# A change to a kernel

A Trainium2 kernel in Tile. Each change is traced through the code before it is run; then its result is given, and at the end why.

## The inputs

From the reference program:

~~~python
D_MODEL = 1024
BATCH = 1
SEQ = 2048
DEPTH = 1
EPS = 1e-6
HG_HEADS = 8
HG_DK = 128
HG_DV = 128
HG_KW = HG_HEADS * HG_DK
HG_WIDTH = HG_HEADS * HG_DV
HG_CHUNK = 64
M2_HEADDIM = 64
M2_WIDTH = D_MODEL
M2_HEADS = M2_WIDTH // M2_HEADDIM
M2_GROUPS = 2
M2_STATE = 128
M2_CONV = 4
M2_CHUNK = 128
M2_CONV_DIM = M2_WIDTH + 2 * M2_GROUPS * M2_STATE
MIX_WIDTH = HG_WIDTH + M2_WIDTH
IN_COLS = 2 * HG_KW + 2 * HG_WIDTH + M2_WIDTH + M2_CONV_DIM + M2_HEADS
kernel_name = "hymba_style_hgrn2_mamba2_hybrid"
_first_inputs = setup_inputs
_narrow_inputs = setup_inputs
~~~

The reference program's inputs, by name, type and shape:

~~~text
x: float32 [1, 2048, 1024]
norm_w: float32 [1, 1024]
w_in: float32 [1, 1024, 6672]
hg_lb_logits: float32 [2, 1024]
hg_norm_w: float32 [1, 1024]
m2_conv_w: float32 [1, 4, 1536]
m2_conv_b: float32 [1, 1536]
m2_dt_bias: float32 [1, 16]
m2_a_log: float32 [1, 16]
m2_d_skip: float32 [1, 16]
m2_norm_w: float32 [1, 1024]
w_out: float32 [1, 2048, 1024]
final_norm_w: float32 [1024]
~~~

## The kernel

This version passes the check below. Parts that the changes do not touch are left out, as marked.

~~~python
from contextlib import ExitStack
import concourse.bass as bass
import concourse.tile as tile
from concourse import mybir
from concourse._compat import with_exitstack
F32 = mybir.dt.float32
F32R = mybir.dt.float32r
I32 = mybir.dt.int32
AF = mybir.ActivationFunctionType
ALU = mybir.AluOpType
AX = mybir.AxisListType
PSUM = bass.MemoryType.PSUM
DRAM = bass.MemoryType.DRAM
P = 128
D = 1024
KT = D // P
S = 2048
TB = 512
NTB = S // TB
WIN = 128
NW = TB // WIN
HG = 8
M2H = 16
# ... lines 24 to 31 stand in the diff
    nc = tc.nc
    V, A, G, T = nc.vector, nc.scalar, nc.gpsimd, nc.tensor
    cp = ctx.enter_context(tc.tile_pool(name="cp", bufs=1))
    wp = ctx.enter_context(tc.tile_pool(name="wp", bufs=2))
    dp = ctx.enter_context(tc.tile_pool(name="dp", bufs=1, space=DRAM))
    pj = ctx.enter_context(tc.tile_pool(name="pj", bufs=2, space=PSUM))
    px = ctx.enter_context(tc.tile_pool(name="px", bufs=6, space=PSUM))
    def bank(name):
        return px.tile([P, TB], F32, tag="mx", name=name)
# ... lines 41 to 60 left out
    rsk = rows[32:48].rearrange("(c h) -> h c", h=2)
    mhalf = cp.tile([P, 1], F32, name="mhalf")
    G.memset(mhalf, -0.5)
# ... lines 64 to 82 stand in the diff
            state["next"] += 1
        return wtiles[i]
    def rstd_cols(r, ss, n):
        G.tensor_scalar(r, ss, 1.0 / n, EPS, ALU.mult, ALU.add)
        G.tensor_tensor(r, r, mhalf.broadcast_to([P, r.shape[-1]]), op=ALU.pow)
    def ss_cols(acc, ps, k=0, n=1):
        nw = acc.shape[-1] // P
        for w in range(nw):
            T.matmul(ps[:, 2 * w:2 * w + 2], lhsT=acc[:, w * P:(w + 1) * P], rhs=ones[:, 0:2],
                     start=(k == 0 and w == 0), stop=(k == n - 1 and w == nw - 1))
        return ps[:, 0:2 * nw].rearrange("p (w r) -> p w r", r=2)[:, :, 0]
    def sum_rows(acc, ps, k=0, n=1):
        T.matmul(ps, lhsT=ones, rhs=acc, start=(k == 0), stop=(k == n - 1))
    def rstd_rows(r, ps, n):
        A.activation(r, ps, AF.Sqrt, scale=1.0 / n, bias=epst)
# ... lines 98 to 104 stand in the diff
    md32 = cp.tile([P, 32], F32, name="md32")
    V.tensor_add(md32, ident[:, 0:32], ident[:, 32:64])
    for i in (2, 3):
# ... lines 108 to 110 left out
    for b in (2, 8):
        nb = 32 // b
        bm = cp.tile([P, nb], F32, name=f"bm{b}")
        V.tensor_reduce(bm, md32.rearrange("p (k r) -> p k r", r=b), axis=AX.X, op=ALU.add)
        bm4 = bm.rearrange("p (g j) -> p g j", j=4)
        m = cp.tile([P, nb // 4, 6, b], F32, name=f"mask{b}")
        for slot, blk in enumerate((0, 1, 2, 1, 0, 0)):
            V.tensor_copy(m[:, :, slot, :], bm4[:, :, blk].unsqueeze(2).broadcast_to([P, nb // 4, b]))
# ... lines 119 to 124 left out
    def lower_bounds():
        V.tensor_tensor(lmx, lbl[:, :, 0], lbl[:, :, 1], op=ALU.max)
        for r in range(2):
            V.tensor_tensor(le[:, :, r], lbl[:, :, r], lmx, op=ALU.subtract)
        A.activation(le, le, AF.Exp)
        V.tensor_tensor(lmx, le[:, :, 0], le[:, :, 1], op=ALU.add)
        V.reciprocal(lmx, lmx)
        V.tensor_tensor(lb, le[:, :, 0], lmx, op=ALU.mult)
        V.tensor_scalar(oml, lb, -1.0, 1.0, ALU.mult, ALU.add)
        A.activation(warm, le[:, 0, 0:1], AF.Sigmoid)
    atts = []
    for i in range(2):
        att = cp.tile([P, NW, P], F32, name=f"att{i}")
        V.memset(att, 0.0)
        atts.append(att)
    hgS = cp.tile([P, HG, P], F32, name="hgS")
    m2S = cp.tile([P, 8, P], F32, name="m2S")
    V.memset(hgS, 0.0)
    hist = cp.tile([P, 12, 3], F32, name="hist")
    V.memset(hist, 0.0)
    rstg = cp.tile([P, NTB, 2, NW], F32, name="rstg")
    V.memset(rstg, 1.0)
    rsx = cp.tile([P, NTB, NW], F32, name="rsx")
    wd = cp.tile([P, KT, 32], F32R, name="wd")
    wdr = cp.tile([P, KT, 16], F32, name="wdr")
    sel = cp.tile([32, 16], F32, name="sel")
    def m2_consts():
        G.memset(m2S, 0.0)
        nc.gpsimd.dma_start(rw, rows.partition_broadcast(P))
        for i in range(2):
            nc.gpsimd.dma_start(dsk[64 * i:64 * i + 64, :], rsk[i].partition_broadcast(64))
# ... lines 156 to 159 left out
    mix_d = [[dp.tile([P, TB], F32, name=f"mixd{e}_{t}") for t in range(NTB)] for e in range(16)]
    rg_d = [dp.tile([32, P], F32, name=f"rgd{t}") for t in range(2)]
    cs_d = [dp.tile([NW * M2H, P], F32, name=f"csd{t}") for t in range(NTB)]
    mid = ExitStack()
# ... lines 164 to 173 stand in the diff
        m = 1
        for z in shape:
            m *= z
        t = t[:, 0:m]
        if len(shape) == 1:
            return t
        names = "abcd"[:len(shape)]
# ... lines 181 to 193 stand in the diff
        V.tensor_copy(r, ssv)
        rstd_cols(r, r, D)
    raw_rs = {}
# ... lines 197 to 206 stand in the diff
                A.activation(sq, xs[k], AF.Square)
            V.scalar_tensor_tensor(hl[:, k, :], xs[k], nw[:, k:k + 1], hh[:, k, :].bitcast(F32),
                                   op0=ALU.mult, op1=ALU.subtract)
            if k:
                V.tensor_add(acc, acc, sq)
# ... lines 212 to 219 stand in the diff
        if tb not in raw_rs:
# ... lines 221 to 265 stand in the diff
            for k in range(2):
                kk = 2 * c + k
                V.scalar_tensor_tensor(xk[k], xk[k], nw[:, kk:kk + 1], rs, op0=ALU.mult, op1=ALU.mult)
# ... lines 269 to 275 stand in the diff
        if ps is None:
            ps = pj.tile([P, TB], F32, tag="pj", name=name)
        n = 0
        for a, b in ((wh, hh), (wl, hh), (wh, hl)):
            for k in range(KT):
                state["mm"] = T.matmul(ps, lhsT=a[:, k, :], rhs=b[:, k, :], start=(n == 0), stop=(n == 23))
                n += 1
        return ps
    def transpose4(dst_ps, src):
        for w in range(NW):
            T.transpose(dst_ps[:, w * P:(w + 1) * P], src[:, w * P:(w + 1) * P], ident)
    n64 = NW * M2H
    def dt_unit(tb, r):
        def p0():
            hh, hl = hts[tb]
            ps = pj.tile([P, TB], F32, tag="pj", name=f"dt{tb}")
            for n in range(2 * KT):
                T.matmul(ps[0:32, :], lhsT=wd[:, n % KT, :], rhs=(hh, hl)[n // KT][:, n % KT, :],
                         start=(n == 0), stop=(n == 2 * KT - 1))
            r["dT"] = slot("t3", [TB], f"dT{tb}")
            A.copy(r["dT"][0:32, :], ps[0:32, :])
        def st(nm, bufs=1):
            return mp.tile([P, NW, M2H], F32, tag=nm, bufs=bufs, name=f"{nm}{tb}")
        def m0():
            dT = r["dT"]
            pn = bank(f"dtn{tb}")
# ... lines 302 to 304 left out
            bc = lambda a: a.unsqueeze(1).broadcast_to([P, NW, M2H])
            xd, s_, s2, pl = st("xd"), st("ds"), st("ds2"), st("dpl")
            ua = mp.tile([P, NW + 1, M2H], F32, tag="du", bufs=1, name=f"du{tb}")
            u = ua[:, 0:NW, :]
            dt = st("dt", 2)
            V.tensor_tensor(xd, pn[:, :n64].rearrange("p (w h) -> p w h", h=M2H), bc(dtb), op=ALU.add)
# ... lines 311 to 313 left out
            A.activation(ua, ua, AF.Exp)
            V.tensor_scalar(s_, u, 2.0, None, ALU.add)
# ... lines 316 to 318 left out
            V.tensor_scalar(pl, s2, 2.0 / 17, 2.0 / 15, ALU.mult, ALU.add)
            for c in (13, 11, 9, 7, 5, 3, 1):
                V.tensor_tensor(pl, pl, s2, op=ALU.mult)
                V.tensor_scalar(pl, pl, 2.0 / c, None, ALU.add)
            V.tensor_tensor(pl, pl, s_, op=ALU.mult)
            V.scalar_tensor_tensor(dt, xd, 0.0, pl, op0=ALU.max, op1=ALU.add)
            a = st("xd")
            V.scalar_tensor_tensor(a, dt, -1.0, bc(ua[:, NW, :]), op0=ALU.mult, op1=ALU.mult)
            r["dt"], r["a"] = dt, a
        def m1():
            dt = r["dt"]
            pc = bank(f"cs{tb}")
# ... lines 331 to 333 left out
            cs, ecl, dec = st("cs", 2), st("ecl", 2), st("dec", 2)
            pcv = pc[:, 0:2 * n64].rearrange("p (z w h) -> p z w h", z=2, h=M2H)
            V.tensor_copy(cs, pcv[:, 0])
            V.tensor_tensor(dec, pcv[:, 1], cs, op=ALU.subtract)
            A.activation(ecl, pcv[:, 1], AF.Exp)
            A.activation(dec, dec, AF.Exp)
            V.tensor_tensor(dec, dec, dt, op=ALU.mult)
            pt = bank(f"cst{tb}")
            T.transpose(pt[0:n64, 0:P], cs.rearrange("p w h -> p (w h)"), ident)
            cst = mp.tile([n64, P], F32, tag="cst", bufs=1, name=f"cst{tb}")
# ... lines 344 to 350 stand in the diff
        G.tensor_copy(u[:, 0:3], hist[:, c, :])
        G.tensor_copy(hist[:, c, :], u[:, TB:TB + 3])
        A.activation(dst, u[:, 3:], AF.Identity, bias=cb_[:, c:c + 1], scale=cw[:, c, 3:4])
        for j in (2, 1, 0):
            V.scalar_tensor_tensor(dst, u[:, j:j + TB], cw[:, c, j:j + 1], dst, op0=ALU.mult, op1=ALU.add)
        A.activation(u[:, 3:], dst, AF.Sigmoid)
        G.tensor_tensor(dst, dst, u[:, 3:], op=ALU.mult)
# ... lines 358 to 373 stand in the diff
        def m1():
            BT, CT = r["BT"], r["CT"]
            Bn, cbT = r["BC"][:, 0], r["BC"][:, 1]
            pc = bank(f"cb{nm}")
            for w in range(NW):
                sl = slice(w * P, (w + 1) * P)
                T.matmul(pc[:, sl], lhsT=BT[:, sl], rhs=CT[:, sl], start=True, stop=True)
            V.tensor_tensor(cbT, pc.rearrange("p (w t) -> p w t", w=NW),
# ... lines 382 to 472 stand in the diff
                G.tensor_tensor(sq["acc"], sq["acc"], t, op=ALU.add)
        def m3():
            ssv = ss_cols(sq["acc"], bank(f"mss{nm}"))
# ... lines 476 to 489 stand in the diff
                n = 0
                for a, b in ((hh, 0), (hh, 1), (hl, 0)):
                    for k in range(KT):
# ... lines 493 to 496 left out
            dst = rec[tb].rearrange("p w h e -> p w (h e)")
            if tb in raw_rs:
                for j in range(2):
                    w = 2 * i + j
                    A.activation(dst[:, w, :], ps[:, 256 * j:256 * j + 256], AF.Copy, scale=rsx[:, tb, w:w + 1])
# ... lines 502 to 513 stand in the diff
            A.activation(f, ps, AF.Sigmoid)
            if ps is not f:
                A.activation(k, ps, AF.Sigmoid, scale=-1.0)
            V.tensor_scalar(f, f, oml[:, hd:hd + 1], lb[:, hd:hd + 1], ALU.mult, ALU.add)
            V.tensor_scalar(k, k, oml[:, hd:hd + 1], None, ALU.mult)
            r["f"], r["k"] = f, k
        def pq():
# ... lines 521 to 533 stand in the diff
            k = r["k"]
            for w in range(NW):
                for j in range(4):
# ... lines 537 to 539 left out
        def m0():
# ... lines 541 to 543 left out
            qr = mvA[:, :, 0:32].rearrange("p w (g r) -> p w g r", r=2)
            qe, qo = qr[:, :, :, 0], qr[:, :, :, 1]
            qfo = mvA[:, :, 32:48]
# ... lines 547 to 553 stand in the diff
                V.tensor_tensor(mb16[:, :, :, 0:4, jj], g4(src), g4(fe), op=ALU.mult)
            r["tot"] = tot = mp.tile([P, 256], F32, tag="tot2", bufs=1, name=f"tot2_{nm}")
            f2 = f.rearrange("p (g r) -> p g r", r=2)
# ... lines 557 to 561 left out
            V.tensor_tensor(atq, pA[:, :, 0:32], md32.unsqueeze(1).broadcast_to([P, NW, 32]), op=ALU.mult)
            V.copy_predicated(atq.rearrange("p w (g r) -> p w g r", r=2)[:, :, :, 1],
                              maskPi.unsqueeze(1).broadcast_to([P, NW, 16]), pA[:, :, 32:48])
        def level(b):
# ... lines 566 to 570 left out
            tb_ = lambda j, n: tt[:, :, j].unsqueeze(2).broadcast_to([P, ng, n])
            V.tensor_tensor(mb[:, :, 4, :], mb[:, :, 3, :], tb_(2, b), op=ALU.mult)
            V.tensor_tensor(mb[:, :, 5:7, :], mb[:, :, 2:5:2, :],
                            tt[:, :, 1].unsqueeze(2).unsqueeze(3).broadcast_to([P, ng, 2, b]), op=ALU.mult)
# ... lines 575 to 581 stand in the diff
                A.copy(nx[:, :, :, 0, :], src[:, :, :, 0, :])
                V.tensor_tensor(nx[:, :, :, 1, :], src[:, :, :, 1, :],
                                t0.unsqueeze(3).broadcast_to([P, 16, 4, 2]), op=ALU.mult)
                V.tensor_tensor(nx[:, :, :, 2:4, :].rearrange("p g s j r -> p g s (j r)"),
# ... lines 586 to 592 stand in the diff
                V.tensor_tensor(nx[:, :, 2:4, :].rearrange("p g j r -> p g (j r)"),
                                mb[:, :, 5:7, :].rearrange("p g j r -> p g (j r)"), tb_(0, 16), op=ALU.mult)
            V.tensor_tensor(tt[:, :, 2], tt[:, :, 2], tt[:, :, 3], op=ALU.mult)
            V.tensor_tensor(tt[:, :, 1], tt[:, :, 1], tt[:, :, 2], op=ALU.mult)
            nt = mp.tile([P, ng], F32, tag=f"tot{4 * b}", bufs=1, name=f"tot{4 * b}_{nm}")
            V.tensor_tensor(nt, tt[:, :, 0], tt[:, :, 1], op=ALU.mult)
            kv = k.rearrange("p (g j r) -> p g j r", j=4, r=b)[:, :, 0:3, :]
            V.tensor_tensor(kv, kv, tt[:, :, 1:4].unsqueeze(3).broadcast_to([P, ng, 3, b]), op=ALU.mult)
# ... lines 601 to 603 left out
            for s0, s1, j0 in ((0, 3, 1), (3, 4, 3), (4, 6, 2)):
                n = s1 - s0
                mkk = masks[b][:, :, s0:s1, :].rearrange("p g s r -> p g (s r)")
                V.copy_predicated(
                    av[:, :, :, j0:j0 + n, :].rearrange("p w g s r -> p w g (s r)"),
                    mkk.unsqueeze(1).broadcast_to([P, NW, gq, n * b]),
                    pv5[:, :, :, s0:s1, :].rearrange("p w g s r -> p w g (s r)"))
        def m1():
# ... lines 612 to 619 stand in the diff
        def m3():
            tot, k, qa, att = r["tot"], r["k"], r["qa"], r["att"]
            ph = bank(f"H{nm}")
            ph2 = ph[:, 0:64].rearrange("p (y c) -> p y c", y=2)
            for w in range(NW):
                for i in range(2):
                    o, p0 = w * P + 64 * i, 64 * (w % 2) + 32 * i
                    T.matmul(ph2[p0:p0 + 32, w // 2, :], lhsT=k[:, o:o + 32], rhs=qa[:, o + 32:o + 64],
                             start=True, stop=True)
            t32 = tot.rearrange("p (g j) -> p g j", j=2)
            q32 = qa.rearrange("p (g j r) -> p g j r", j=2, r=32)
            k32 = k.rearrange("p (g j r) -> p g j r", j=2, r=32)
            b32 = lambda j: t32[:, :, j].unsqueeze(2).broadcast_to([P, 8, 32])
# ... lines 633 to 636 left out
            for a in range(2):
                for i in range(2):
                    A.copy(att[64 * i:64 * i + 32, a::2, 64 * i + 32:64 * i + 64],
                           ph2[64 * a + 32 * i:64 * a + 32 * i + 32, :, :])
        def m4():
            k, qa, att, t64 = r["k"], r["qa"], r["att"], r["t64"]
            ph = bank(f"G{nm}")
            ph2 = ph[:, 0:128].rearrange("p (y c) -> p y c", y=2)
            for w in range(NW):
                o, p0 = w * P, 64 * (w % 2)
                T.matmul(ph2[p0:p0 + 64, w // 2, :], lhsT=k[:, o:o + 64], rhs=qa[:, o + 64:o + 128],
                         start=True, stop=True)
            t64v = t64.rearrange("p (g j) -> p g j", j=2)
            q64 = qa.rearrange("p (g j r) -> p g j r", j=2, r=64)
            k64 = k.rearrange("p (g j r) -> p g j r", j=2, r=64)
            b64 = lambda j: t64v[:, :, j].unsqueeze(2).broadcast_to([P, NW, 64])
            V.tensor_tensor(k64[:, :, 0, :], k64[:, :, 0, :], b64(1), op=ALU.mult)
            V.tensor_tensor(q64[:, :, 1, :], q64[:, :, 1, :], b64(0), op=ALU.mult)
            r["tw"] = tw = mp.tile([P, NW], F32, tag="totw", bufs=1, name=f"totw_{nm}")
            V.tensor_tensor(tw, t64v[:, :, 0], t64v[:, :, 1], op=ALU.mult)
            for a in range(2):
                A.copy(att[0:64, a::2, 64:128], ph2[64 * a:64 * a + 64, :, :])
# ... lines 659 to 681 stand in the diff
            po = bank(f"o{nm}")
            for w in range(NW):
# ... lines 684 to 690 stand in the diff
            rr = mp.tile([P, NW], F32, tag="hr", bufs=2, name=f"hr{nm}")
            rstd_cols(rr, ss, P)
# ... lines 693 to 698 stand in the diff
            transpose4(poT, r["on"])
            V.scalar_tensor_tensor(sg, poT, hgn[:, hd:hd + 1], sg, op0=ALU.mult, op1=ALU.mult)
            nc.sync.dma_start(mix_d[hd][tb], sg)
        return [pf, pq, pg], list(zip(DUES, (m0, m1, m2, m3, m4, mk, m5, m6, m7)))
    pend = []
    count = {"p": 0}
    def flush(upto):
        while pend and pend[0][0] <= upto:
            pend.pop(0)[1]()
    def plan(stages, base, newest=False):
        pend.extend((base + due, m, -base if newest else base - (1 << 20)) for due, m in stages)
        pend.sort(key=lambda z: (z[0], z[2]))
# ... lines 711 to 714 left out
    def run(unit, hooks={}, newest=False):
        ps, ms = unit
        plan(ms, count["p"], newest)
        for i, p in enumerate(ps):
# ... lines 719 to 790 stand in the diff
            T.transpose(pt[0:32, 0:P], rstg.rearrange("p a g w -> p (a g w)"), ident)
            rgs = mp.tile([32, P], F32, tag="cst", bufs=1, name=f"rgs{half}")
# ... lines 793 to 828 stand in the diff
        raw = wp.tile([P, KT, P], F32, tag="raw", bufs=3, name=f"wor{e}")
        nc.sync.dma_start(raw, wout[e])
        hi = pool.tile([P, KT, P], F32R, tag="wh", bufs=bufs, name=f"woh{e}")
        lo = pool.tile([P, KT, P], F32R, tag="wl", bufs=bufs, name=f"wol{e}")
        A.copy(hi, raw)
        V.tensor_sub(lo, raw, hi.bitcast(F32))
        wos[e] = (hi, lo)
    mixes, rgbs, xos = {}, {}, {}
    HB = TB // 2
    blocks = [(tb, 0, TB) for tb in range(NTB - 1)] + [(NTB - 1, 0, HB), (NTB - 1, HB, HB)]
    LAST = len(blocks) - 1
    def mix_get(bl, e, lo=V):
        tb, c0, n = blocks[bl]
        cs_ = slice(c0, c0 + n)
        if bl == 0 and e < 4 and bl not in xos:
            mr = wp.tile([P, 2, TB], F32, tag="raw", bufs=3, name=f"mr{bl}_{e}")
        else:
            mr = o1.tile([P, 2, TB], F32, tag="mr", bufs=2, name=f"mr{bl}_{e}")
        for i in range(2):
            nc.sync.dma_start(mr[:, i, 0:n], mix_d[e + i][tb][:, cs_])
        if e >= 8:
            if e in (8, 12) and c0 == 0:
                rgb = o1.tile([P, NW, P], F32, tag="rgb", bufs=2, name=f"rgb{tb}_{e}")
                r0 = (tb * 2 + (e - 8) // 4) * NW
                nc.sync.dma_start(rgb, rg_d[tb // 2][r0:r0 + NW, :].partition_broadcast(P))
# ... lines 854 to 857 left out
        mh = wp.tile([P, 2, TB], F32R, tag="wh", bufs=5, name=f"mh{bl}_{e}")
        ml = wp.tile([P, 2, TB], F32R, tag="wl", bufs=5, name=f"ml{bl}_{e}")
        A.copy(mh[:, :, 0:n], mr[:, :, 0:n])
        lo.tensor_tensor(ml[:, :, 0:n], mr[:, :, 0:n], mh[:, :, 0:n].bitcast(F32), op=ALU.subtract)
        for i in range(2):
            mixes[bl, e + i] = (mh[:, i, 0:n], ml[:, i, 0:n])
    def out_mm(bl, e, ds_):
        wh, wl = wos[e]
        mh, ml = mixes[bl, e]
        for d in ds_:
            for n, (a, b) in enumerate(((wh, mh), (wl, mh), (wh, ml))):
                T.matmul(pss[d], lhsT=a[:, d, :], rhs=b, start=(e == 0 and n == 0), stop=(e == 15 and n == 2))
    def acc_bank(bl, d):
        ps = pj.tile([P, TB], F32, tag="pj", name=f"po{bl}_{d}") if d < 2 else bank(f"po{bl}_{d}")
# ... lines 872 to 888 left out
    def finish_a(bl):
        n = blocks[bl][2]
        sum_rows(accs[bl], bks[bl])
        rs = op.tile([P, TB], F32, tag="ors", bufs=1, name=f"ors{bl}")[:, 0:n]
        rstd_rows(rs, bks[bl], D)
        accs[bl] = rs
    def finish_b(bl):
        tb, c0, n = blocks[bl]
        rs, xo = accs[bl], xos[bl]
# ... lines 898 to 901 left out
    for bl, (tb, c0, n) in enumerate(blocks):
# ... lines 903 to 926 left out
        for d in range(KT):
# ... lines 928 to 931 left out
            sq = wp.tile([P, 2, TB], F32, tag="raw", bufs=3, name=f"osq{bl}_{d}")[:, 0, 0:n]
            A.activation(sq, xo[:, d, :], AF.Square)
            V.tensor_add(accs[bl], accs[bl], sq)
    ps = pss[0]
    for d in range(KT):
        V.tensor_tensor(xo[:, d, :], pss[d], xo[:, d, :], op=ALU.add)
        sq = wp.tile([P, 2, TB], F32, tag="raw", bufs=3, name=f"osqz_{d}")[:, 0, 0:HB]
# ... lines 939 to 946 left out
    rs = op.tile([P, TB], F32, tag="ors", bufs=1, name="orsz")[:, 0:HB]
    A.copy(rs, ps)
    for eng, q, d0, d1 in ((V, nc.sync, 0, 3), (G, nc.scalar, 6, 8), (V, nc.scalar, 3, 6)):
        src = rs if eng is G else ps
# ... lines 951 to 953 left out
def kernel(x, norm_w, w_in, hg_lb_logits, hg_norm_w, m2_conv_w, m2_conv_b, m2_dt_bias,
# ... lines 955 to 960 left out
    xT = c(x[0].reshape(NTB, TB, KT, P).transpose(0, 3, 2, 1))
# ... lines 962 to 980 left out
    args = [nc.dram_tensor(n, a.shape, mybir.dt.from_np(a.dtype), kind="ExternalInput").ap()
            for n, a in arrays.items()]
    args.append(nc.dram_tensor("outT", (NTB, P, KT, TB), F32, kind="ExternalOutput").ap())
# ... lines 984 to 988 left out
~~~

## The check

Each version is built for the chip and then run in the instruction-level simulator with its race detector on. The run must end, and the outputs must be finite and agree with the reference within bounds. A version can fail by a data race, a semaphore race, a deadlock, NaN or inf, wrong values, a read of memory that it has not written, or a refusal by the build. The simulator fills memory that was never written with NaN and refuses most reads of bytes that still belong to an earlier tile. Tile gives a tile its slot at its first write; tiles of one tag take their slots in the order in which the code first writes them, while other ready work may be reordered; a deadlock over slots is found when the kernel is built. The race detector takes semaphore waits and drains, with what follows from them, as order. Queue order serves between TensorE's matmuls and transposes, except in the row-tile case below; on another engine it does not order a compute instruction's write after an earlier compute instruction's read, whatever the distance. It also counts as data races, when nothing orders them, two engines on one PSUM bank and 32-partition quadrant, reads included; two matmuls from different row tiles of one tiling mode into one bank and quadrant; and two Pool instructions in which different Q7 cores both read or both write the same 16 partitions, the cores being counted from each operand's start partition. A wait on an engine's compute instruction covers its earlier compute instructions. Most reads of SBUF or PSUM bytes last written under another tensor's name are refused, padding included.

## Change 1, to the kernel above

~~~diff
--- before.py
+++ after.py
@@ -24,8 +24,10 @@
 EPS = 1e-6
 NCT = 52
 PRE = 3
-MDUES = (3, 5, 6)
-M0DUES = (4, 5, 6)
+NS = 15
+NB = 7
+MDUES = (1, 3, 4, 6, 7)
+M0DUES = (1, 4, 5, 7, 8)
 DUES = (3, 4, 5, 6, 7, 8, 9, 10, 11)
 @with_exitstack
 def hybrid_layer(ctx, tc, xT, wt, wdt, wout, small, rows, out):
@@ -64,19 +66,33 @@
     epst = cp.tile([P, 1], F32, name="epst")
     G.memset(epst, EPS)
     worder = []
-    wpos = {}
     wtiles = {}
-    state = {"next": 0, "att": 0, "k": 0}
+    state = {"next": 0, "mm": None}
+    whd = [dp.tile([P, KT, P], F32, name=f"whd{c}") for c in range(NCT)]
+    wld = [dp.tile([P, KT, P], F32, name=f"wld{c}") for c in range(NCT)]
+    unsaved = []
+    def w_save(keep):
+        while len(unsaved) > keep:
+            c, hi, lo = unsaved.pop(0)
+            nc.sync.dma_start(whd[c], hi.bitcast(F32))
+            nc.sync.dma_start(wld[c], lo.bitcast(F32))
     def w_emit(i, eng=nc.sync):
-        c = worder[i]
-        raw = wp.tile([P, KT, P], F32, tag="raw", bufs=3, name=f"wr{i}")
+        tb, c = worder[i]
         hi = wp.tile([P, KT, P], F32R, tag="wh", bufs=5, name=f"wh{i}")
         lo = wp.tile([P, KT, P], F32R, tag="wl", bufs=5, name=f"wl{i}")
+        wtiles[i] = (hi, lo)
+        if tb:
+            w_save(0)
+            nc.sync.dma_start(hi.bitcast(F32), whd[c])
+            state["wdma"] = nc.sync.dma_start(lo.bitcast(F32), wld[c])
+            return
+        raw = wp.tile([P, KT, P], F32, tag="raw", bufs=3, name=f"wr{i}")
         for z in ([slice(0, 2), slice(2, 8)] if i == 0 else [slice(0, 8)]):
             state["wdma"] = eng.dma_start(raw[:, z], wt[c][:, z])
             A.copy(hi[:, z], raw[:, z])
             (G if i in (1, 2) or c >= 32 else V).tensor_tensor(lo[:, z], raw[:, z], hi[:, z].bitcast(F32), op=ALU.subtract)
-        wtiles[i] = (hi, lo)
+        unsaved.append((c, hi, lo))
+        w_save(1)
     def w_get(i):
         while state["next"] < min(len(worder), i + PRE):
             w_emit(state["next"])
@@ -98,7 +114,8 @@
         V.reciprocal(r, r)
     def bcast_cols(r, pool, ps, name):
         n = r.shape[-1]
-        dg = pool.tile([P, NW, P], F32, tag="dg", bufs=1, name=f"dg_{name}")
+        dg = wp.tile([P, KT, P], F32, tag="raw", bufs=3, name=f"dg_{name}") if pool is None else pool.tile(
+            [P, NW, P], F32, tag="dg", bufs=1, name=f"dg_{name}")
         for w in range(n):
             V.tensor_scalar(dg[:, w, :], ident, r[:, w:w + 1], None, ALU.mult)
         T.matmul(ps, lhsT=ones, rhs=dg[:, 0:n, :].rearrange("p w t -> p (w t)"), start=True, stop=True)
@@ -164,10 +181,7 @@
     mp = mid.enter_context(tc.tile_pool(name="mp", bufs=2, side="right"))
     hstack = ExitStack()
     hp = hstack.enter_context(tc.tile_pool(name="hp", bufs=2))
-    KB2 = 512
-    SLOTS = {"t1": (KB2, 2), "t2": (KB2, 2), "t3": (768, 2), "t4": (KB2, 3), "t5": (KB2, 2), "t6": (KB2, 1),
-             "t7": (KB2, 1), "t8": (KB2, 1), "t9": (KB2, 2), "ta": (KB2, 2), "mb2": (896, 1), "mb8": (896, 1),
-             "csb": (1024, 2), "BC": (1024, 2), "ecsT": (KB2, 2)}
+    SLOTS = {"s": (512, NS), "b": (1024, NB), "t3": (768, 2)}
     def slot(tag, shape, name):
         n, bufs = SLOTS[tag]
         t = mp.tile([P, n], F32, tag=tag, bufs=bufs, name=name)
@@ -181,13 +195,13 @@
         return t.rearrange(f"p ({' '.join(names)}) -> p {' '.join(names)}",
                            **{c: v for c, v in zip(names[1:], shape[1:])})
     hts = {}
-    def first_load(tb, tags):
+    def first_load(tb):
         xs = []
-        for tag in tags:
-            k, n = len(xs), SLOTS[tag][0] // TB
-            t = slot(tag, [n, TB], f"x{tb}_{k}")
-            nc.sync.dma_start(t, xT[tb, :, k:k + n, :])
-            xs += [t[:, i, :] for i in range(n)]
+        for c in range(4):
+            t = slot("b", [2, TB], f"x{tb}_{c}")
+            for i in range(2):
+                nc.sync.dma_start(t[:, i, :], xT[tb, :, 2 * c + i, :])
+                xs.append(t[:, i, :])
         return xs
     def x_rstd(tb, ssv):
         r = rsx[:, tb, :]
@@ -197,10 +211,10 @@
     def prep_raw(tb, xs):
         hh = hp.tile([P, KT, TB], F32R, tag="hh", name=f"hr{tb}")
         hl = hp.tile([P, KT, TB], F32R, tag="hl", name=f"lr{tb}")
-        acc = hp.tile([P, TB], F32, tag="pacc", bufs=1, name=f"pacc{tb}")
+        acc = slot("s", [TB], f"pacc{tb}")
         for k in range(KT):
             done = A.activation(hh[:, k, :], xs[k], AF.Copy, scale=nw[:, k:k + 1])
-            sq = acc if k == 0 else slot(("t9", "mb2", "mb8")[k % 3], [TB], f"sq{tb}_{k}")
+            sq = acc if k == 0 else slot("s", [TB], f"sq{tb}_{k}")
             if k < 4:
                 G.tensor_tensor(sq, xs[k], xs[k], op=ALU.mult)
             else:
@@ -212,8 +226,8 @@
         hts[tb] = (hh, hl)
         x_rstd(tb, ss_cols(acc, bank(f"ss{tb}")))
         ps = bank(f"hb{tb}")
-        bcast_cols(rsx[:, tb, :], hp, ps, f"hr{tb}")
-        raw_rs[tb] = slot("ta", [TB], f"rawrs{tb}")
+        bcast_cols(rsx[:, tb, :], None, ps, f"hr{tb}")
+        raw_rs[tb] = slot("s", [TB], f"rawrs{tb}")
         A.copy(raw_rs[tb], ps)
         return done.ins
     def scaled(tb, ps, dst):
@@ -221,45 +235,39 @@
             return ps
         V.tensor_tensor(dst, ps, raw_rs[tb], op=ALU.mult)
         return dst
-    def stats(tb, xs=None):
-        acc = hp.tile([P, TB], F32, tag="pacc", bufs=1, name=f"pacc{tb}")
-        if xs is not None:
-            for k in range(KT):
-                if k == 0:
-                    A.activation(acc, xs[k], AF.Square)
-                    continue
-                sq = slot("t9", [TB], f"sq{tb}_{k}")
-                A.activation(sq, xs[k], AF.Square)
-                V.tensor_add(acc, acc, sq)
-        else:
-            for c in range(4):
-                xr = wp.tile([P, 2, TB], F32, tag="raw", bufs=3, name=f"xa{tb}_{c}")
-                nc.sync.dma_start(xr, xT[tb, :, 2 * c:2 * c + 2, :])
-                A.activation(xr, xr, AF.Square)
-                if c == 0:
-                    V.tensor_add(acc, xr[:, 0, :], xr[:, 1, :])
+    def stats(tb):
+        box = {}
+        def part(c):
+            if c == 0:
+                box["acc"] = slot("s", [TB], f"pacc{tb}")
+            acc = box["acc"]
+            xr = wp.tile([P, 2, TB], F32, tag="raw", bufs=3, name=f"xa{tb}_{c}")
+            nc.sync.dma_start(xr, xT[tb, :, 2 * c:2 * c + 2, :])
+            A.activation(xr, xr, AF.Square)
+            if c == 0:
+                V.tensor_add(acc, xr[:, 0, :], xr[:, 1, :])
+            else:
+                for k in range(2):
+                    V.tensor_add(acc, acc, xr[:, k, :])
+            if c == 3:
+                x_rstd(tb, ss_cols(acc, bank(f"ss{tb}")))
+        return [lambda c=c: part(c) for c in range(4)]
+    def prep(tb, xs=None):
+        box = {}
+        def part(c):
+            if c == 0:
+                if xs is None:
+                    ps = bank(f"hb{tb}")
+                    bcast_cols(rsx[:, tb, :], None, ps, f"h{tb}")
+                    box["rs"] = slot("s", [TB], f"prs{tb}")
+                    A.copy(box["rs"], ps)
                 else:
-                    for k in range(2):
-                        V.tensor_add(acc, acc, xr[:, k, :])
-        finish = lambda: x_rstd(tb, ss_cols(acc, bank(f"ss{tb}")))
-        if xs is not None:
-            return finish
-        finish()
-    def after_w():
-        return tc.issue_after(state["wdma"].ins) if "wdma" in state else ExitStack()
-    def prep(tb, xs=None):
-        raw_rs.pop(tb, None)
-        ps = bank(f"hb{tb}")
-        bcast_cols(rsx[:, tb, :], hp, ps, f"h{tb}")
-        rs = hp.tile([P, TB], F32, tag="pacc", bufs=1, name=f"prs{tb}")
-        A.copy(rs, ps)
-        hh = hp.tile([P, KT, TB], F32R, tag="hh", name=f"hh{tb}")
-        hl = hp.tile([P, KT, TB], F32R, tag="hl", name=f"hl{tb}")
-        for c in range(4):
+                    box["rs"] = raw_rs[tb]
+                box["h"] = tuple(hp.tile([P, KT, TB], F32R, tag=t, name=f"{t}{tb}") for t in ("hh", "hl"))
+            rs, (hh, hl) = box["rs"], box["h"]
             if xs is None:
                 xr = wp.tile([P, 2, TB], F32, tag="raw", bufs=3, name=f"xb{tb}_{c}")
-                with after_w():
-                    nc.sync.dma_start(xr, xT[tb, :, 2 * c:2 * c + 2, :])
+                nc.sync.dma_start(xr, xT[tb, :, 2 * c:2 * c + 2, :])
                 xk = [xr[:, 0, :], xr[:, 1, :]]
             else:
                 xk = xs[2 * c:2 * c + 2]
@@ -269,7 +277,13 @@
                 A.copy(hh[:, kk, :], xk[k])
                 E = V if kk % 2 else G
                 E.tensor_tensor(hl[:, kk, :], xk[k], hh[:, kk, :].bitcast(F32), op=ALU.subtract)
-        hts[tb] = (hh, hl)
+            if c == 3:
+                new_hts[tb] = (hh, hl)
+        return [lambda c=c: part(c) for c in range(4)]
+    new_hts = {}
+    def use(tb):
+        raw_rs.pop(tb, None)
+        hts[tb] = new_hts[tb]
     def proj(h, w, name, ps=None):
         hh, hl = h
         wh, wl = w
@@ -344,7 +358,7 @@
             A.copy(cst, pt[0:n64, 0:P])
             nc.sync.dma_start(cs_d[tb], cst)
             r.update(cs=cs, ecl=ecl, dec=dec)
-        return [p0], [(2, m0), (5, m1)]
+        return [p0], [(1, m0), (3, m1)]
     def conv_silu(ps, c, name, dst):
         u = slot("t3", [TB + 3], f"u_{name}")
         A.copy(u[:, 3:], ps)
@@ -358,16 +372,16 @@
     def bc_unit(tb, g, ws, r):
         nm = f"{g}_{tb}"
         def p0():
-            r["BT"] = slot("t5", [TB], f"BT{nm}")
+            r["BT"] = slot("s", [TB], f"BT{nm}")
             conv_silu(proj(hts[tb], w_get(ws[0]), f"pB{nm}"), 8 + g, f"B{nm}", r["BT"])
         def p1():
-            r["CT"] = slot("t4", [TB], f"CT{nm}")
+            r["CT"] = slot("s", [TB], f"CT{nm}")
             conv_silu(proj(hts[tb], w_get(ws[1]), f"pC{nm}"), 10 + g, f"C{nm}", r["CT"])
         def m0():
             BT, CT = r["BT"], r["CT"]
             pB = bank(f"tB{nm}")
             transpose4(pB, BT)
-            BC = slot("BC", [2, NW, P], f"BC{nm}")
+            BC = slot("b", [2, NW, P], f"BC{nm}")
             Bn = BC[:, 0]
             A.copy(Bn.rearrange("p w n -> p (w n)"), pB)
             r["BC"] = BC
@@ -382,91 +396,84 @@
                             triu.unsqueeze(1).broadcast_to([P, NW, P]), op=ALU.mult)
             r["Bn"], r["cb"] = Bn, cbT
         return [p0, p1], [(3, m0), (4, m1)]
-    def m2_decay(tb, ct, dts, cbT):
-        nm = f"{ct}_{tb}"
-        h0 = 2 * ct
-        csb = slot("csb", [NW, 2, P], f"csb{nm}")
-        src = cs_d[tb].rearrange("(w h) t -> w h t", h=M2H)[:, h0:h0 + 2, :]
-        nc.sync.dma_start(csb, src.partition_broadcast(P))
-        ecs = slot("ecsT", [NW, P], f"ecs{nm}")
-        for i in range(2):
-            nc.sync.dma_start(ecs[64 * i:64 * i + 64], src[:, i, :].partition_broadcast(64))
-        A.activation(ecs, ecs, AF.Exp)
-        for w in range(NW):
-            for i in range(2):
-                V.tensor_scalar(csb[:, w, i, :], csb[:, w, i, :], dts["cs"][:, w, h0 + i:h0 + i + 1],
-                                0.0, ALU.subtract, ALU.min)
-        csf = csb.rearrange("p w h t -> p (w h t)")
-        A.activation(csf, csf, AF.Exp)
-        V.tensor_tensor(csb, csb, cbT.unsqueeze(2).broadcast_to([P, NW, 2, P]), op=ALU.mult)
-        return csb, ecs
-    def m2_unit(tb, g, c, ws, bcs, dts_, sq, carry, last, r):
+    def m2_unit(tb, g, c, ws, bcs, dts, sq, r):
         ct = 4 * g + c
-        bc = bcs[tb]
+        bc = bcs
         nm = f"{ct}_{tb}"
         h0 = 2 * ct
         v4 = lambda a: a.rearrange("p (w h e) -> p w h e", w=NW, h=2)
         sc = lambda a: a[:, :, h0:h0 + 2].unsqueeze(3).broadcast_to([P, NW, 2, 64])
-        dts = dts_[tb]
         def p0():
-            r["xs"] = slot("t1", [TB], f"xs{nm}")
+            r["xs"] = slot("s", [TB], f"xs{nm}")
             conv_silu(proj(hts[tb], w_get(ws[0]), f"px{nm}"), ct, f"x{nm}", r["xs"])
         def p1():
             pz = proj(hts[tb], w_get(ws[1]), f"pz{nm}")
-            r["sz"] = sz = slot("t2", [TB], f"sz{nm}")
+            r["sz"] = sz = slot("s", [TB], f"sz{nm}")
             A.activation(sz, pz, AF.Sigmoid)
             V.tensor_tensor(sz, pz, sz, op=ALU.mult)
+        def ml():
+            r["csb"] = csb = slot("b", [NW, 2, P], f"csb{nm}")
+            src = cs_d[tb].rearrange("(w h) t -> w h t", h=M2H)[:, h0:h0 + 2, :]
+            nc.sync.dma_start(csb, src.partition_broadcast(P))
+            r["ecs"] = ecs = slot("s", [NW, P], f"ecs{nm}")
+            for i in range(2):
+                nc.sync.dma_start(ecs[64 * i:64 * i + 64], src[:, i, :].partition_broadcast(64))
         def md():
-            r["dcy"][tb] = m2_decay(tb, ct, dts, bc["cb"])
+            csb, ecs = r["csb"], r["ecs"]
+            for w in range(NW):
+                for i in range(2):
+                    V.tensor_scalar(csb[:, w, i, :], csb[:, w, i, :], dts["cs"][:, w, h0 + i:h0 + i + 1],
+                                    0.0, ALU.subtract, ALU.min)
+            A.activation(ecs, ecs, AF.Exp)
+            csf = csb.rearrange("p w h t -> p (w h t)")
+            A.activation(csf, csf, AF.Exp)
+            V.tensor_tensor(csb, csb, bc["cb"].unsqueeze(2).broadcast_to([P, NW, 2, P]), op=ALU.mult)
         def m0():
             pxn = bank(f"xn{nm}")
             transpose4(pxn, r["xs"])
-            r["xdt"] = xn = slot(("t6", "t7")[tb % 2], [TB], f"xn{nm}")
+            r["xdt"] = xn = slot("s", [TB], f"xn{nm}")
             A.copy(xn, pxn)
-            r["xdc"] = xdc = slot(("mb2", "mb8")[tb % 2], [TB], f"xdc{nm}")
+            r["xdc"] = xdc = slot("s", [TB], f"xdc{nm}")
             V.tensor_tensor(v4(xdc), v4(xn), sc(dts["dec"]), op=ALU.mult)
             V.tensor_tensor(v4(xn), v4(xn), sc(dts["dt"]), op=ALU.mult)
+        def advance(dst, prev, w):
+            for i in range(2):
+                sl = slice(i * 64, i * 64 + 64)
+                V.scalar_tensor_tensor(dst[:, sl], prev[:, sl], dts["ecl"][:, w, h0 + i:h0 + i + 1],
+                                       r["pS"][:, w * P + i * 64:w * P + i * 64 + 64], op0=ALU.mult, op1=ALU.add)
         def m1():
-            xdc, xdt = r["xdc"], r["xdt"]
-            csb, _ = r["dcy"][tb]
-            pS = bank(f"S{nm}")
+            xdc, xdt, csb = r["xdc"], r["xdt"], r["csb"]
+            r["pS"] = pS = bank(f"S{nm}")
             for w in range(NW):
                 sl = slice(w * P, (w + 1) * P)
                 T.matmul(pS[:, sl], lhsT=bc["Bn"][:, w, :], rhs=xdc[:, sl], start=True, stop=True)
-            St = slot("t9", [NW, P], f"mS{nm}")
-            prevs = [carry["S"]]
-            for w in range(NW):
-                dst = m2S[:, ct, :] if (w == NW - 1 and last) else St[:, w, :]
-                for i in range(2):
-                    sl = slice(i * 64, i * 64 + 64)
-                    V.scalar_tensor_tensor(dst[:, sl], prevs[w][:, sl], dts["ecl"][:, w, h0 + i:h0 + i + 1],
-                                           pS[:, w * P + i * 64:w * P + i * 64 + 64],
-                                           op0=ALU.mult, op1=ALU.add)
-                prevs.append(dst)
-            carry["S"] = prevs[NW]
-            r["prevs"] = prevs
+            St = slot("s", [NW - 1, P], f"mS{nm}")
+            r["prevs"] = prevs = [m2S[:, ct, :]]
+            for w in range(NW - 1):
+                advance(St[:, w, :], prevs[w], w)
+                prevs.append(St[:, w, :])
             pd = bank(f"yd{nm}")
             for w in range(NW):
                 for i in range(2):
                     T.matmul(pd[64 * i:64 * i + 64, w * P:(w + 1) * P],
                              lhsT=xdt[:, w * P + i * 64:w * P + i * 64 + 64], rhs=csb[:, w, i, :],
                              start=True, stop=True)
-            r["y"] = y = slot("t8", [TB], f"y{nm}")
+            r["y"] = y = slot("s", [TB], f"y{nm}")
             V.scalar_tensor_tensor(y, r["xs"], dsk[:, ct:ct + 1], pd, op0=ALU.mult, op1=ALU.add)
         def m2():
-            y, prevs = r["y"], r["prevs"]
-            _, ecs = r["dcy"][tb]
+            y, prevs, ecs = r["y"], r["prevs"], r["ecs"]
             po = bank(f"yo{nm}")
             for w in range(NW):
                 sl = slice(w * P, (w + 1) * P)
                 T.matmul(po[:, sl], lhsT=prevs[w], rhs=bc["CT"][:, sl], start=True, stop=True)
             t = ecs.rearrange("p w t -> p (w t)")
             V.tensor_tensor(t, po, t, op=ALU.mult)
+            advance(m2S[:, ct, :], prevs[NW - 1], NW - 1)
             V.tensor_tensor(y, y, t, op=ALU.add)
             V.tensor_tensor(y, y, r["sz"], op=ALU.mult)
             nc.sync.dma_start(mix_d[8 + ct][tb], y)
             if c == 0:
-                sq["acc"] = slot("ta", [TB], f"sqa{nm}")
+                sq["acc"] = slot("s", [TB], f"sqa{nm}")
                 A.activation(sq["acc"], y, AF.Square)
             else:
                 A.activation(t, y, AF.Square)
@@ -476,14 +483,14 @@
             ss = mp.tile([P, NW], F32, tag="mss", bufs=2, name=f"mss{nm}")
             V.tensor_copy(ss, ssv)
             rstd_cols(rstg[:, tb, g, :], ss, 512)
-        return [p0, p1], [(3, md)] + list(zip(M0DUES if ct == 0 else MDUES, (m0, m1, m2))) + ([(9, m3)] if c == 3 else [])
+        return [p0, p1], list(zip(M0DUES if ct == 0 else MDUES, (ml, md, m0, m1, m2))) + ([(9, m3)] if c == 3 else [])
     NQ = 4 * NW
     def v_step(tb, pr, i, ws, rec):
         def p0():
             hh, hl = hts[tb]
             wv = [w_get(z) for z in ws]
             if i == 0:
-                rec[tb] = slot(("csb", "BC")[pr % 2], [NW, 2, P], f"v{pr}_{tb}")
+                rec[tb] = slot("b", [NW, 2, P], f"v{pr}_{tb}")
             ps = pj.tile([P, TB], F32, tag="pj", name=f"pv{pr}_{tb}_{i}")
             for j in range(2):
                 w = 2 * i + j
@@ -502,12 +509,11 @@
             else:
                 A.copy(dst[:, 2 * i:2 * i + 2, :].rearrange("p w c -> p (w c)"), ps)
         return [p0], []
-    def hg_unit(tb, hd, ws, vrec, carry, last, r):
+    def hg_unit(tb, hd, ws, vrec, r):
         nm = f"{hd}_{tb}"
         by32 = lambda a: a.rearrange("p (w t) -> p w t", t=32)
         def pf():
-            f, k = slot("t1", [TB], f"f{nm}"), slot(("t2", "t2", "t5")[state["k"] % 3], [TB], f"k{nm}")
-            state["k"] += 1
+            f, k = slot("s", [TB], f"f{nm}"), slot("s", [TB], f"k{nm}")
             ps = scaled(tb, proj(hts[tb], w_get(ws[0]), f"pf{nm}"), f)
             if ps is f:
                 A.activation(k, ps, AF.Sigmoid, scale=-1.0)
@@ -521,13 +527,13 @@
             r["mvA"] = mvA = slot("t3", [NQ, 48], f"mvA{nm}")
             ps = proj(hts[tb], w_get(ws[1]), f"pq{nm}")
             mq = mvA[:, :, 0:32]
-            ps = scaled(tb, ps, slot("t9", [TB], f"qr{nm}") if tb in raw_rs else None)
+            ps = scaled(tb, ps, slot("s", [TB], f"qr{nm}") if tb in raw_rs else None)
             A.activation(mq, by32(ps), AF.Sigmoid)
             V.tensor_tensor(mq, by32(ps), mq, op=ALU.mult)
         def pg():
             ps = proj(hts[tb], w_get(ws[2]), f"pg{nm}", bank(f"pg{nm}") if tb in raw_rs else None)
-            ps = scaled(tb, ps, slot("t9", [TB], f"gr{nm}") if tb in raw_rs else None)
-            r["sg"] = sg = slot("t4", [TB], f"sg{nm}")
+            ps = scaled(tb, ps, slot("s", [TB], f"gr{nm}") if tb in raw_rs else None)
+            r["sg"] = sg = slot("s", [TB], f"sg{nm}")
             A.activation(sg, ps, AF.Sigmoid)
             V.tensor_tensor(sg, ps, sg, op=ALU.mult)
         def quarters(ps, cols):
@@ -547,7 +553,7 @@
             V.tensor_tensor(qfo, qo, fo, op=ALU.mult)
             psA = bank(f"A{nm}")
             quarters(psA, lambda Q: mvA[:, Q, :])
-            r["MB2"] = MB2 = slot("mb2", [64, 7, 2], f"MB2_{nm}")
+            r["MB2"] = MB2 = slot("b", [64, 7, 2], f"MB2_{nm}")
             mb16 = MB2.rearrange("p (w g) s r -> p w g s r", g=4)
             g4 = lambda a: a.rearrange("p w (g j) -> p w g j", j=4)
             for jj, src in ((0, qe), (1, qfo)):
@@ -575,7 +581,7 @@
             ps = bank(f"B{b}_{nm}")
             quarters(ps, lambda Q: mb[:, Q * gq:(Q + 1) * gq, 1:7, :].rearrange("p g s r -> p g (s r)"))
             if b == 2:
-                r["MB8"] = MB8 = slot("mb8", [16, 7, 8], f"MB8_{nm}")
+                r["MB8"] = MB8 = slot("b", [16, 7, 8], f"MB8_{nm}")
                 nx = MB8[:, :, 0:4, :].rearrange("p g s (j r) -> p g s j r", r=2)
                 src = mb.rearrange("p (g s) j r -> p g s j r", s=4)
                 t0 = tot.rearrange("p (g s j) -> p g s j", s=4, j=4)[:, :, :, 0]
@@ -586,7 +592,7 @@
                                 src[:, :, :, 5:7, :].rearrange("p g s j r -> p g s (j r)"),
                                 t0.unsqueeze(3).broadcast_to([P, 16, 4, 4]), op=ALU.mult)
             else:
-                r["qa"] = slot(("t7", "t6")[tb % 2], [TB], f"qa{nm}")
+                r["qa"] = slot("s", [TB], f"qa{nm}")
                 nx = r["qa"].rearrange("p (g j r) -> p g j r", j=4, r=8)
                 A.copy(nx[:, :, 0, :], mb[:, :, 0, :])
                 V.tensor_tensor(nx[:, :, 1, :], mb[:, :, 1, :], tb_(0, 8), op=ALU.mult)
@@ -612,8 +618,7 @@
             level(2)
         def m2():
             level(8)
-            r["att"] = att = atts[state["att"] % 2]
-            state["att"] += 1
+            r["att"] = att = atts[hd % 2]
             for j in range(4):
                 qs = slice(32 * j, 32 * j + 32)
                 G.tensor_copy(att[qs, :, qs], r["atq"][qs])
@@ -659,23 +664,24 @@
         def mk():
             pk = bank(f"kT{nm}")
             transpose4(pk, r["k"])
-            r["kn"] = slot("t8", [TB], f"kn{nm}")
+            r["kn"] = slot("s", [TB], f"kn{nm}")
             A.copy(r["kn"], pk)
         def m5():
-            kn, tw = r["kn"], r["tw"]
+            kn = r["kn"]
             v = vrec[tb][:, :, hd % 2, :]
             pS = bank(f"hS{nm}")
             for w in range(NW):
                 sl = slice(w * P, (w + 1) * P)
                 T.matmul(pS[:, sl], lhsT=kn[:, sl], rhs=v[:, w, :], start=True, stop=True)
-            St = slot("t9", [NW, P], f"hSt{nm}")
-            r["prevs"] = prevs = [carry["S"]]
-            for w in range(NW):
-                dst = hgS[:, hd, :] if (w == NW - 1 and last) else St[:, w, :]
-                V.scalar_tensor_tensor(dst, prevs[w], tw[:, w:w + 1], pS[:, w * P:(w + 1) * P],
-                                       op0=ALU.mult, op1=ALU.add)
-                prevs.append(dst)
-            carry["S"] = prevs[NW]
+            r["pS"] = pS
+            St = slot("s", [NW - 1, P], f"hSt{nm}")
+            r["prevs"] = prevs = [hgS[:, hd, :]]
+            for w in range(NW - 1):
+                advance(St[:, w, :], w)
+                prevs.append(St[:, w, :])
+        def advance(dst, w):
+            V.scalar_tensor_tensor(dst, r["prevs"][w], r["tw"][:, w:w + 1], r["pS"][:, w * P:(w + 1) * P],
+                                   op0=ALU.mult, op1=ALU.add)
         def m6():
             qa, att, prevs = r["qa"], r["att"], r["prevs"]
             v = vrec[tb][:, :, hd % 2, :]
@@ -684,7 +690,7 @@
                 sl = slice(w * P, (w + 1) * P)
                 T.matmul(po[:, sl], lhsT=att[:, w, :], rhs=v[:, w, :], start=True, stop=False)
                 T.matmul(po[:, sl], lhsT=qa[:, sl], rhs=prevs[w], start=False, stop=True)
-            on = slot("ta", [TB], f"on{nm}")
+            on = slot("s", [TB], f"on{nm}")
             ss = mp.tile([P, NW], F32, tag="hss", bufs=2, name=f"hss{nm}")
             A.activation(on, po, AF.Square)
             V.tensor_reduce(ss, on.rearrange("p (w e) -> p w e", w=NW), axis=AX.X, op=ALU.add)
@@ -693,6 +699,7 @@
             r["on"] = on2 = on
             V.tensor_tensor(on2.rearrange("p (w e) -> p w e", w=NW), po.rearrange("p (w e) -> p w e", w=NW),
                             rr.unsqueeze(2).broadcast_to([P, NW, P]), op=ALU.mult)
+            advance(hgS[:, hd, :], NW - 1)
         def m7():
             sg = r["sg"]
             poT = bank(f"oT{nm}")
@@ -719,72 +726,9 @@
             step(p)
             if i in hooks:
                 hooks[i]()
-    wslot = {}
-    def need(half, c):
-        key = (half, c)
-        if key not in wslot:
-            wslot[key] = len(worder)
-            worder.append(c)
-        return wslot[key]
-    hrec = {}
-    def hg_phase(half, pairs):
-        out_ = []
-        t0, t1 = 2 * half, 2 * half + 1
-        def rec(pr):
-            return hrec.setdefault((half, pr), {})
-        def units(hd):
-            carry = {"S": hgS[:, hd, :]}
-            ws = [need(half, c) for c in (8 + hd, hd, 24 + hd)]
-            return [(hg_unit, (tb, hd, ws, rec(hd // 2), carry, tb == t1, {})) for tb in (t0, t1)]
-        def vs(pr):
-            ws = [need(half, 16 + 2 * pr + i) for i in range(2)]
-            return [(v_step, (tb, pr, i, ws, rec(pr))) for tb in (t0, t1) for i in range(2)]
-        for pr in pairs:
-            a = units(2 * pr)
-            nxt = pr + 1 if pr + 1 in pairs else None
-            if pr == pairs[0]:
-                v = vs(pr)
-                out_ += [a[0], v[0], v[1], a[1], v[2], v[3]]
-                b = units(2 * pr + 1)
-                v = vs(nxt) if nxt else []
-                out_ += [b[0]] + v[0:2] + [b[1]] + v[2:4]
-            else:
-                v = vs(nxt) if nxt else None
-                b = units(2 * pr + 1)
-                for i, u in enumerate(a + b):
-                    out_.append(u)
-                    if v:
-                        out_.append(v[i])
-            if half == 0 and pr in (1, 2):
-                out_.append((stats, (pr + 1,)))
-        if half == 0 and 3 in pairs:
-            out_ = out_[:-1] + [(prep, (t0 + 2,))] + out_[-1:] + [(prep, (t1 + 2,))]
-        return out_
-    def m2_phase(half):
-        out_ = []
-        t0, t1 = tbs = (2 * half, 2 * half + 1)
-        dts = {tb: {} for tb in tbs}
-        for g in range(2):
-            ws = [need(half, 48 + g), need(half, 50 + g)]
-            bcs, sq = {tb: {} for tb in tbs}, {tb: {} for tb in tbs}
-            units = {}
-            for c in range(4):
-                ct = 4 * g + c
-                w2 = [need(half, 40 + ct), need(half, 32 + ct)]
-                carry = {"S": m2S[:, ct, :]}
-                dcy = {}
-                for tb in tbs:
-                    units[c, tb] = (m2_unit, (tb, g, c, w2, bcs, dts, sq[tb], carry, tb == t1, {"dcy": dcy}))
-            pre = {tb: ([(dt_unit, (tb, dts[tb]))] if g == 0 else []) + [(bc_unit, (tb, g, ws, bcs[tb]))]
-                   for tb in tbs}
-            if g == 0:
-                out_ += pre[t0] + [units[0, t0]] + pre[t1] + [units[0, t1]]
-            else:
-                out_ += pre[t0] + pre[t1] + [units[0, t0], units[0, t1]]
-            out_ += [units[1, t0], units[1, t1]]
-            out_ += [units[2, t0], units[2, t1], units[3, t0], units[3, t1]]
-        out_.append((rg_store, (half,)))
-        return out_
+    def need(tb, c):
+        worder.append((tb, c))
+        return len(worder) - 1
     def rg_store(half):
         def m0():
             pt = bank(f"rgt{half}")
@@ -793,36 +737,85 @@
             A.copy(rgs, pt[0:32, 0:P])
             nc.sync.dma_start(rg_d[half], rgs)
         return [], [(8, m0)]
-    jobs = hg_phase(0, (0,)) + m2_phase(0) + hg_phase(0, (1, 2, 3)) + hg_phase(1, (0, 1, 2, 3)) + m2_phase(1)
+    def block_jobs(tb):
+        out_ = []
+        dts, vrec, bcs, sq = {}, {}, {}, {}
+        add = lambda fn, *args: out_.append((fn, args))
+        def H(hd):
+            add(hg_unit, tb, hd, [need(tb, c) for c in (8 + hd, hd, 24 + hd)], vrec.setdefault(hd // 2, {}), {})
+        def VV(pr):
+            ws = [need(tb, 16 + 2 * pr + i) for i in range(2)]
+            for i in range(2):
+                add(v_step, tb, pr, i, ws, vrec.setdefault(pr, {}))
+        def B(g):
+            add(bc_unit, tb, g, [need(tb, 48 + g), need(tb, 50 + g)], bcs.setdefault(g, {}))
+        def M(ct):
+            add(m2_unit, tb, ct // 4, ct % 4, [need(tb, 40 + ct), need(tb, 32 + ct)], bcs.setdefault(ct // 4, {}),
+                dts, sq.setdefault(ct // 4, {}), {})
+        def call(f):
+            add(None, f)
+        if tb == 0:
+            H(0)
+            VV(0)
+            call(lambda: use(0))
+        else:
+            call(lambda: use(tb))
+            VV(0)
+        add(dt_unit, tb, dts)
+        if tb:
+            H(0)
+        B(0)
+        M(0)
+        H(1)
+        M(1)
+        VV(1)
+        H(2)
+        M(2)
+        H(3)
+        M(3)
+        VV(2)
+        nxt = stats(tb + 1) if tb + 1 < NTB else [lambda: None] * 4
+        call(nxt[0])
+        H(4)
+        call(nxt[1])
+        B(1)
+        call(nxt[2])
+        M(4)
+        call(nxt[3])
+        H(5)
+        nxt = prep(tb + 1) if tb + 1 < NTB else [lambda: None] * 4
+        M(5)
+        call(nxt[0])
+        VV(3)
+        call(nxt[1])
+        H(6)
+        call(nxt[2])
+        M(6)
+        call(nxt[3])
+        H(7)
+        M(7)
+        if tb % 2:
+            add(rg_store, tb // 2)
+        return out_
+    jobs = [j for tb in range(NTB) for j in block_jobs(tb)]
     w_emit(0, nc.scalar)
     state["next"] = 1
-    x0 = first_load(0, ("t1", "t1", "t2", "t2", "t4", "t4", "t7", "t8"))
+    x0 = first_load(0)
     with tc.issue_after(prep_raw(0, x0)):
         lower_bounds()
     w_get(0)
-    x1 = first_load(1, ("BC", "BC", "ecsT", "ecsT", "t5", "t6"))
-    def again():
-        prep(0)
+    again = prep(0, x0)
+    def consts():
         with tc.issue_after(state["mm"].ins):
             m2_consts()
-    late = []
-    def second():
-        late[0]()
-        prep(1, x1)
-    HOOKS = {0: {0: lambda: late.append(stats(1, x1)), 2: second}, 3: {2: again}}
+    HOOKS = {0: {1: again[0], 2: again[1]}, 1: {0: again[2]}, 2: {0: again[3]}}
     for i, (fn, args) in enumerate(jobs):
-        if fn in (stats, prep):
-            fn(*args)
+        if fn is None:
+            args[0]()
             continue
-        if fn is v_step:
-            continue
-        unit = fn(*args)
-        for g_, a_ in jobs[i + 1:i + 3]:
-            if g_ is v_step:
-                unit[0].insert(len(unit[0]) - (i > 0), g_(*a_)[0][0])
-            else:
-                break
-        run(unit, HOOKS.get(i, {}), fn is hg_unit and 1 < args[1] < 6)
+        run(fn(*args), HOOKS.get(i, {}))
+        if i == 0:
+            consts()
     hstack.close()
     wos = {}
     def wo_get(e, pool, bufs):
~~~

### Trace

**Step 1. Hunks in order.**
- Constants: NS=15, NB=7; MDUES and M0DUES grow to five entries.
- Weights: `whd`, `wld` in DRAM; `w_save`; `w_emit` reloads hi and lo when `tb` is nonzero.
- `bcast_cols` with pool None uses tag `raw`.
- SLOTS becomes `s` (512×15), `b` (1024×7), `t3` (768×2).
- `first_load`, `prep_raw`: x in four `b` slots, acc and squares in `s`.
- `stats`, `prep` become four parts each; `use` switches `hts`.
- `dt_unit` dues become 1 and 3.
- `bc_unit`, `m2_unit`, `v_step`, `hg_unit` take `s` or `b` slots. The last state update moves to m2 (Mamba) or m6 (HGRN), so `pS` and `tw` live longer. `att` is picked by `hd % 2`.
- Jobs run block by block; hooks and consts move.

**Step 2. Saved weights.** In block 0, emitting i appends to `unsaved`, and `w_save(1)` stores i−1 to `whd[c]`. wh has 5 slots, and the save of i precedes the first write of tile i+5, so no slot cycle arises. At the first `tb=1` emit, `w_save(0)` stores the last one before any reload. Every c of 0..51 appears once per block: H takes 8+hd, hd, 24+hd; VV takes 16..23; B takes 48..51; M takes 32..47. So each `whd[c]` is written before `nc.sync.dma_start(hi.bitcast(F32), whd[c])`, and DRAM tiles carry tracked dependencies.

Both DMA sides are F32, so no cast is asked of a sync DMA; the Trainium skill ties casts to the GpSimd queue. The bits are those that were already in an F32R tile. Whether some builder check objects to an F32R tile written through its F32 view is not stated by the skill; that stays as a small risk.

**Step 3. Weight order and lifetime.** `need` appends when the job is added, so `worder` follows run order. With PRE=3, a v_step calling `w_get(i)` and `w_get(i+1)` emits through i+3, leaving i..i+3 live: four of five slots. The second v_step still reads i and i+1, with nothing further emitted. `worder[0]` is (0, 8), matching `w_emit(0, nc.scalar)`.

**Step 4. Timeline.** The body of `step` is left out; taking p then flush at that count, block 0 steps run: H0 1–3, VV0 4–5, dt 6, B0 7–8, M0 9–10, H1 11–13, M1 14–15, VV1 16–17, H2 18–20, M2 21–22, H3 23–25, M3 26–27, VV2 28–29, H4 30–32, B1 33–34, M4 35–36, H5 37–39, M5 40–41, VV3 42–43, H6 44–46, M6 47–48, H7 49–51, M7 52–53.

Producers come first: dt m1 at 8 writes `cs_d`, and M0 `ml` at 9 reads it. B0 m1 at 10 gives `cb`, and M0 `md` is at 12. B1 m1 at 36 precedes M4 `md` at 37. M7's m3 falls at 60, before `rg_store` at 61.

**Step 5. Does tag `b` deadlock at 7?** At the start x0 holds four until `again[3]`, called after step 5. v0 comes at 4, MB2 at 3 and MB8 at 4: 4+1+2=7, which just fits, and MB2 ends inside that stage. Middle, at 14–15: BC0, v0, csb0, csb1, MB2, MB8 make 6. End, at 52: BC1, v3, csb6, csb7, MB2, MB8 make 6. At 54 v0 of the next block replaces the MB pair. No cycle.

**Step 6. Does tag `s` deadlock at 15?** CT lives from B until the group's last m2, and sqa from c=0's m2 to m3.
- At 15: CT, M0's xs, sz, ecs, xn, xdc, St, y, H1's k, sg, qa, M1's xs, sz, ecs: 14.
- At 26: after M3's xs there are CT, sqa, H2's sg, qa, kn, M2's xs, sz, ecs, xn, xdc, H3's k, sg, and that xs: 13. H2 m5 adds St (14), then kn ends (13). M2 m1 adds St and y: 15, exactly full. It then releases xs, xn and xdc before M3's ecs.
- At 31: CT, sqa, pacc1, H3's sg, qa, kn, M3's xs, sz, ecs, xn, xdc, H4's f, k make 13; the same pattern reaches 15.
- At 45, with prs in place of pacc, and at 52: 15 again.
- At 57, the block boundary: 14.

The peak equals NS and never passes it. It rests on f ending at m0, partly left out, and on the flush order by base.

**Step 7. Other tags.** `totw` has bufs=1 and `tw` now lives from m4 (b+7) to m6 (b+10). The closest H bases are 17/22 and 43/48, so the next m4 is at b+12, after m6. `t3`: mvA spans pq to m0 with only pg between; dT ends at its own m0 on the same step. `cs`, `ecl`, `dec` and `dt` have two buffers, and the next block takes the second, of `dt` in m0 at 56 and of the others in m1 at 58, while M7 finishes.

**Step 8. PSUM.** `pS` of H spans m5 to m6 and `pS` of M spans m1 to m2. At 26–27, hS, S and yd are held before the o, yo and level banks come; hS ends with m6 and the others are short, under six. The last `advance` reads `pS` on VectorE alone, and no matmul enters that bank before its release.

**Step 9. State order.** `prevs` holds `m2S[:, ct, :]`, then St 0..2. In m2 the matmuls read `prevs[0]` before `advance(m2S[:, ct, :], prevs[NW - 1], NW - 1)`; Tile orders this write after the read. HGRN does the same with hgS, and `r["prevs"]` is the list being appended, so index w exists. The next block's m1 comes tens of steps later. `hist` per channel runs block 0,1,2,3 in order.

**Step 10. Normalised inputs.** Is `hts` switched too early? Hooks place again[0], again[1] inside H0 and [2], [3] after the two v_steps; `use(0)` is job 3, so `new_hts[0]` exists. Raw-mode scaling with `raw_rs[0]` covers H0 and VV0 only, then is popped. `prep_raw` leaves x unchanged, so scaling x0 in place later is sound. hh slots: hr0 and hh0; `prep(1)` takes hr0's, whose readers ended at step 5. `stats(1)` part 3 fills rsx after M4, and `prep(1)` part 0 reads it after M5. dg writes four blocks and reads `dg[:, 0:n, :]` only.

**Step 11. Constants, att, space.** `consts` follows job 0, when `state["mm"]` is set; its values are first needed at step 6 or later. `atts[hd % 2]` alternates for consecutive heads, 7 to 0 included. Slots shrink from 16640 to 16384 words, and hp loses pacc and dg, so space falls.

**Step 12. The tail.** After the loop H7 and M7 stages are still pending; the draining lines are left out. The printed output phase begins with block 0, whose mixes are complete.

**Step 13. Weighing.** No fault is found on the printed lines. The riskiest access is St and y of M2's m1 at 26, filling `s` to 15; `"s": (512, NS)` with NS=15 closes it. The leading alternative would be a slot deadlock if a left-out line holds a tile longer, then a build refusal over the F32 view. The forecast is a pass.

Verdict before the run: it passes the check (chance of passing: 77 in 100).

### Result

The version passed the check. It also gave the right result on a Trainium2 chip.

## Why change 1 passed

A near version produced NaN or inf:

~~~text
NonfiniteError: csd0_295 has 131072 nan elements, 100%
~~~

From that version to this one:

~~~diff
--- before.py
+++ after.py
@@ -28,4 +28,5 @@
 NB = 7
 MDUES = (1, 3, 4, 6, 7)
+M0DUES = (1, 4, 5, 7, 8)
 DUES = (3, 4, 5, 6, 7, 8, 9, 10, 11)
 @with_exitstack
@@ -358,5 +359,5 @@
             nc.sync.dma_start(cs_d[tb], cst)
             r.update(cs=cs, ecl=ecl, dec=dec)
-        return [p0], [(2, m0), (5, m1)]
+        return [p0], [(1, m0), (3, m1)]
     def conv_silu(ps, c, name, dst):
         u = slot("t3", [TB + 3], f"u_{name}")
@@ -483,5 +484,5 @@
             V.tensor_copy(ss, ssv)
             rstd_cols(rstg[:, tb, g, :], ss, 512)
-        return [p0, p1], list(zip(MDUES, (ml, md, m0, m1, m2))) + ([(9, m3)] if c == 3 else [])
+        return [p0, p1], list(zip(M0DUES if ct == 0 else MDUES, (ml, md, m0, m1, m2))) + ([(9, m3)] if c == 3 else [])
     NQ = 4 * NW
     def v_step(tb, pr, i, ws, rec):
~~~

The easiest break is the DRAM round trip of the cumulative sums in block 0. `dt_unit`'s m1 writes `cs_d[tb]`, and `m2_unit`'s `ml` reads it. The deciding rule comes from the code and the message: Tile orders a read after a write only if the write is issued earlier, and here the due numbers set issue order.

In block 0 the bases are 0 for H(0), 3 for VV(0), 5 for `dt_unit`, 6 for B(0) and 8 for M(0). `return [p0], [(1, m0), (3, m1)]` issues m1 at 5+3=8, and `ml`, due 1, comes at 8+1=9. In the near version `(5, m1)` falls at 10, after `ml`, so `cs_d[0]` is read before anything has written it.

The message fits: csd0 is all NaN, and 131072 = 128 × 4 × 2 × 128, the elements of the `csb` broadcast read, likely the refused one. `M0DUES` also begins with 1, so it does not move `ml`; it only delays the later stages.

From block 1 on, H(0) stands between `dt_unit` and B(0), so even `(5, m1)` would precede `ml`; no run shows that separately. Before this change the read sat in `m2_decay` at due 3, 8+3=11 for these bases, after 10.

The trace in hindsight. The forecast was right. Step 4 decided it: "dt m1 at 8 writes `cs_d`, and M0 `ml` at 9 reads it" is the order that the near version breaks. Step 6 has false counts, the first being "At 15: ... 14". M0's m1 (base 8) goes before H1's m2 (base 10), so xs, xn and xdc are free before qa is written, and in M0's m1 xdc is free before St is written and xn before y, so the peak there is 11. Step 5 also counts tag `b` too high: x0 does not hold four slots until again[3], because each part of `prep` is the last reader of its own x0 tile, so at 4 two x0 tiles, v0, MB2 and MB8 make 5, not 7. In the middle MB2 ends in H1's m1 before M1's `ml` writes csb1, which makes 5, and at 52 csb6 and MB2 both end before csb7, which makes 4. That it fits in 7 still holds. Step 6's later peaks of 15 and the 14 at 57 are too high as well: the last matmuls that read kn, xdc and xn come before St or y is first written, so 26, 31, 45 and 52 stay at 13 and 57 at 12; that they fit in 15 still holds. Step 13 named the `s` slots as riskiest rather than this read. The pass settles the doubts over the F32 view of F32R tiles and over a slot deadlock. Steps 4, 6 and 12 rested on left-out lines: the body of `step`, f's last reader and the final drain.

To carry over. When a change moves a load earlier or retimes stages by due numbers, add base and due for the producer and the reader of each DRAM tile, in the first block separately, and check that the write is issued first.
